# A change to a kernel

A Trainium2 kernel in raw Bass. Each change is traced through the code before it is run; then its result is given, and at the end why.

## The inputs

From the reference program:

~~~python
D_MODEL = 1024
BATCH = 1
SEQ = 1024
DEPTH = 1
N_META = 16
EPS = 1e-6
MLA_HEADS = 8
Q_LORA_RANK = 384
KV_LORA_RANK = 256
QK_NOPE_DIM = 128
QK_ROPE_DIM = 64
V_HEAD_DIM = 128
MLA_WIDTH = MLA_HEADS * V_HEAD_DIM
ROPE_THETA = 10000.0
Q_BLOCK = 128
HGRN_KEY_DIM = 128
HGRN_HEADS = D_MODEL // HGRN_KEY_DIM
HGRN_VAL_DIM = D_MODEL // HGRN_HEADS
HGRN_K_WIDTH = HGRN_HEADS * HGRN_KEY_DIM
HGRN_V_WIDTH = HGRN_HEADS * HGRN_VAL_DIM
CHUNK = 64
SUB_CHUNK = 16
N_SUB = CHUNK // SUB_CHUNK
HGRN_PAD = CHUNK - N_META
D_FF = -(-8 * D_MODEL // (3 * 256)) * 256
IN_SIZES = [Q_LORA_RANK, KV_LORA_RANK, QK_ROPE_DIM,
            HGRN_K_WIDTH, HGRN_K_WIDTH, HGRN_K_WIDTH, HGRN_V_WIDTH, HGRN_V_WIDTH,
            D_MODEL, D_MODEL]
IN_WIDTH = int(sum(IN_SIZES))
IN_SPLIT = [int(v) for v in np.cumsum(IN_SIZES)[:-1]]
kernel_name = "hybrid_mla_hgrn2_gated_encoder"
_drawn_inputs = setup_inputs
def setup_inputs(seed: int = 0) -> dict:
    key = jax.random.key(seed)
    ks = jax.random.split(key, 20)
    f32 = jnp.float32
    nrm = lambda k, shape, fan_in: jax.random.normal(k, shape, f32) * fan_in ** -0.5
    gain = lambda k, shape: 1.0 + 0.02 * jax.random.normal(k, shape, f32)
    return {
        "x": jax.random.normal(ks[0], (BATCH, SEQ, D_MODEL), f32),
        "meta_tokens": jax.random.normal(ks[1], (N_META, D_MODEL), f32),
        "g_mix_pre": gain(ks[2], (DEPTH, D_MODEL)),
        "w_in": nrm(ks[3], (DEPTH, D_MODEL, IN_WIDTH), D_MODEL),
        "g_cq": gain(ks[4], (DEPTH, Q_LORA_RANK)),
        "g_ckv": gain(ks[5], (DEPTH, KV_LORA_RANK)),
        "w_uq": nrm(ks[6], (DEPTH, Q_LORA_RANK, MLA_HEADS * (QK_NOPE_DIM + QK_ROPE_DIM)), Q_LORA_RANK),
        "w_ukv": nrm(ks[7], (DEPTH, KV_LORA_RANK, MLA_HEADS * (QK_NOPE_DIM + V_HEAD_DIM)), KV_LORA_RANK),
        "lb_logits": 0.1 * jax.random.normal(ks[8], (DEPTH + 1, 2, HGRN_K_WIDTH), f32),
        "g_hgrn": gain(ks[9], (DEPTH, HGRN_VAL_DIM)),
        "w_o": nrm(ks[10], (DEPTH, D_MODEL, D_MODEL), D_MODEL),
        "g_mix_post": gain(ks[11], (DEPTH, D_MODEL)),
        "g_ffn_pre": gain(ks[12], (DEPTH, D_MODEL)),
        "w_gate": nrm(ks[13], (DEPTH, D_MODEL, D_FF), D_MODEL),
        "w_up": nrm(ks[14], (DEPTH, D_MODEL, D_FF), D_MODEL),
        "w_down": nrm(ks[15], (DEPTH, D_FF, D_MODEL), D_FF),
        "g_ffn_post": gain(ks[16], (DEPTH, D_MODEL)),
    }
def setup_inputs(seed=0):
    import zlib
    import numpy as np
    out = dict(_drawn_inputs(seed))
    spreads = {}
    factors = {'meta_tokens': 2.798,
     'g_cq': 8.0,
     'g_ckv': 8.0,
     'lb_logits': 22.475,
     'g_hgrn': 25.128,
     'g_mix_post': 3.428,
     'g_ffn_pre': 3.474,
     'g_ffn_post': 17.473}
    for name, (base, spread) in spreads.items():
        noise = np.random.default_rng([zlib.crc32(name.encode()), seed]).standard_normal(out[name].shape)
        drawn = base * np.exp(spread * noise) if base else spread * noise
        out[name] = __import__('jax').numpy.asarray(drawn.astype(out[name].dtype))
    for name, factor in factors.items():
        out[name] = (out[name] * factor).astype(out[name].dtype)
    return out
~~~

## The kernel

This version passes the check below. Parts that the changes do not touch are left out, as marked.

~~~python
from contextlib import ExitStack
import numpy as np
import concourse.bass as bass
from concourse import mybir
F32 = mybir.dt.float32
F32R = mybir.dt.float32r
U32 = mybir.dt.uint32
ACT = mybir.ActivationFunctionType
ALU = mybir.AluOpType
AX = mybir.AxisListType
P = 128
D = 1024
SEQ = 1024
META = 16
L = SEQ + META
# ... lines 16 to 19 left out
KT = D // P
HEADS = 8
# ... lines 22 to 30 left out
HALF = 512
GC = HALF // CH
TT = SEQ // P
# ... lines 34 to 36 left out
class At:
    def __init__(self, base, j=None, step=1):
        self.base, self.j, self.step = base, j, step
    def count(self, per, k, lag=0):
        n = (self.base - lag) * per + k
        return n if self.j is None else self.j * (per * self.step) + n
    def index(self):
        return self.base if self.j is None else self.j * self.step + self.base
class Signal:
    def __init__(self, sem, per):
        self.sem, self.per = sem, per
    def wait(self, eng, at, k, lag=0):
        n = at.count(self.per, k, lag)
        if at.j is None and n <= 0:
            return
        assert at.j is not None or n > 0
        eng.wait_ge(self.sem, n)
# ... lines 54 to 57 left out
class Weights:
# ... lines 59 to 63 left out
        self.hi, self.lo = (sb(f"w_{n}", [P, 2 * KT * P], F32R) for n in ("hi", "lo"))
        self.sem_in = [Signal(t.sem(f"w_in{i}"), 3 * 16) for i in range(2)]
        self.hi_done, self.lo_done = Signal(t.sem("w_hi_done"), 6), Signal(t.sem("w_lo_done"), 6)
# ... lines 67 to 70 left out
    def blocks(self):
        return [[x[:, i * KT * P:(i + 1) * KT * P].rearrange("p (k m) -> p k m", k=KT) for i in range(2)]
                for x in (self.raw, self.hi, self.lo)]
# ... lines 74 to 76 left out
def normalize_and_values(nc, t, hn_hi, hn_lo, weights):
    with ExitStack() as c:
        def sb(name, shape, dt=F32):
            return c.enter_context(nc.sbuf_tensor(name, shape, dt))
# ... lines 81 to 94 left out
        bank = [c.enter_context(nc.psum_tensor(f"n_bank{i}", [P, HALF], F32)) for i in range(BANKS)]
        sum_bank = c.enter_context(nc.psum_tensor("n_sums", [P, HALF], F32))
        sem = t.sem
# ... lines 98 to 120 left out
        with nc.Block() as block:
            @block.sync
            def _(sp):
# ... lines 124 to 142 left out
                for n, (part, tile) in enumerate(units):
                    rows = P if tile < TT else META
# ... lines 145 to 153 left out
            def _(act):
# ... lines 155 to 176 left out
                def evict(n):
                    part, tile = units[n]
                    rows = P if tile < TT else META
# ... lines 180 to 305 left out
            def _(pe):
# ... lines 307 to 312 left out
                def token_sums():
                    pe.wait_ge(consts_in, 16)
                    pe.wait_ge(added, KT - 1)
                    for tile in range(UNITS):
                        rows = P if tile < TT else META
# ... lines 318 to 362 left out
        self.after = [sum(len(x) for x in chunks[:s + 1]) for s in range(6)]
# ... lines 364 to 393 left out
def hgrn_heads(nc, t, hn_hi, hn_lo, weights):
    with ExitStack() as c:
        def sb(name, shape, dt=F32):
            return c.enter_context(nc.sbuf_tensor(name, shape, dt))
        w_raw, w_hi, w_lo, w_in, w_hi_done, w_lo_done = weights.of_blocks()
# ... lines 399 to 420 left out
        bank = [c.enter_context(nc.psum_tensor(f"h_bank{i}", [P, HALF], F32)) for i in range(8)]
# ... lines 422 to 458 left out
        with nc.Block() as block:
            @block.sync
            def _(sp):
                def load(p, s):
                    w_hi_done.wait(sp, p, s - 1)
                    w_lo_done.wait(sp, p, s - 1)
                    sp.dma_start(w_raw[s % 2][:], dram_block(t.d["w_hgrn"], p.index() * 6 + s)
                                 ).then_inc(w_in[s % 2].sem, 16)
# ... lines 467 to 502 left out
            def _(act):
# ... lines 504 to 552 left out
                def weight_hi(p, s):
                    w_in[s % 2].wait(act, p, 16 * (s // 2 + 1))
                    proj_done.wait(act, p, projections(p).after[s - 2] if s >= 2 else 0)
                    act.copy(w_hi[s % 2][:], w_raw[s % 2][:]).then_inc(w_hi_done.sem, 1)
# ... lines 557 to 734 left out
            def _(pe):
                def turn(h, i):
                    if i == 0:
                        ends_done.wait(pe, h, 1)
                        ends_copied.wait(pe, h, 5, lag=1)
                        kept.wait(pe, h, 2, lag=1)
                        pe.matmul(ends_bank[0:META, 0:P], ends[FWD][:, SEQ:L], t.const("ident"), start=True,
                                  stop=True).then_inc(ends_turned.sem, 1)
                        return
                    dd, g = TURNS[i - 1]
                    ends_done.wait(pe, h, dd + 1)
                    ends_copied.wait(pe, h, i)
                    for u in range(GC):
                        a = (g * GC + u) * CH
                        last = pe.transpose(ends_bank[:, u * P:(u + 1) * P], ends[dd][:, a:a + CH],
                                            t.const("ident"))
                    last.then_inc(ends_turned.sem, 1)
# ... lines 752 to 853 left out
class Latents:
    def __init__(self, t, weights, memory, semaphores):
        def sb(name, shape, dt=F32):
            return memory.enter_context(t.nc.sbuf_tensor(name, shape, dt))
        def signal(name, per):
            return Signal(semaphores.enter_context(t.nc.semaphore(name)), per)
        self.mixed_first = sb("mixed_first", [P, KT, HALF])
# ... lines 861 to 865 left out
        self.kr = {"hi": sb("kr_hi", [P, LP], F32R)}
        with ExitStack() as place:
            self.kr["lo"] = place.enter_context(t.nc.sbuf_tensor("kr_lo", [P, LP], F32R))
# ... lines 869 to 872 left out
        self.weights = (*(x[0] for x in weights.blocks()),
                        signal("aw_in", 16), signal("aw_hi_done", 1), signal("aw_lo_done", 1))
def latents(nc, t, lat):
    with ExitStack() as c:
        def sb(name, shape, dt=F32):
            return c.enter_context(nc.sbuf_tensor(name, shape, dt))
# ... lines 879 to 883 left out
        TILES = [("ckv", 0), ("ckv", 1), ("cq", 0), ("cq", 1), ("cq", 2)]
# ... lines 885 to 889 left out
        hi, lo = ({n: lat.parts[n, x] for n in ("ckv", "cq")} for x in ("hi", "lo"))
        turned = sb("kr_turned", [P, L])
        bank = [c.enter_context(nc.psum_tensor(f"l_bank{i}", [P, HALF], F32)) for i in range(8)]
        sum_banks = {"cq": bank[3:5], "ckv": bank[5:8]}
        sem = t.sem
        w_in, table_in = [sem(f"lw_in{i}") for i in range(2)], sem("table_in")
        w_hi_done, w_lo_done = sem("lw_hi_done"), sem("lw_lo_done")
# ... lines 897 to 905 left out
        with nc.Block() as block:
            @block.sync
            def _(sp):
# ... lines 909 to 914 left out
                for n, (half, tile) in enumerate(units):
                    rows = P if tile < TT else META
# ... lines 917 to 931 left out
            def _(act):
                def weight_hi(b):
                    act.wait_ge(w_in[b], 16)
                    act.copy(w_hi[b][:], w_raw[b][:]).then_inc(w_hi_done, 1)
# ... lines 936 to 946 left out
                def value_copy(u):
                    rows = P if units[u][1] < TT else META
# ... lines 949 to 993 left out
                    dve.tensor_tensor(lat.kr["lo"][:, key_at(a, w)], bank[x][:, 0:w],
                                      lat.kr["hi"][:, key_at(a, w)].bitcast(F32), ALU.subtract
                                      ).then_inc(lo_done["kr"], 1)
# ... lines 997 to 1022 left out
def attention_heads(nc, t, weights, lat, used):
    with ExitStack() as c:
        def sb(name, shape, dt=F32):
            return c.enter_context(nc.sbuf_tensor(name, shape, dt))
        rec = [sb(f"rec{i}", [P, HALF]) for i in range(2)]
        mixed_second = sb("mixed_second", [P, HALF])
# ... lines 1029 to 1031 left out
        w_raw, w_hi, w_lo, w_in, w_hi_done, w_lo_done = lat.weights
# ... lines 1033 to 1037 left out
        TILES, QS = TT + 1, HALF // P
# ... lines 1039 to 1041 left out
        v_raw = t.raw[:, QS * L:QS * L + TILES * P].rearrange("p (k m) -> p k m", k=TILES)
        v = {(x, i): sb(f"v_{x}{i}", [P, TILES, P], F32R) for x in both_parts for i in range(2)}
        q_swapped = t.raw[:, QS * L + TILES * P:QS * L + TILES * P + HALF]
        prob = [t.raw[:, 0:QS * L].rearrange("p (j k) -> p j k", j=QS), sb("prob1", [P, QS, L])]
        RING = 3
        turned_hi = [sb(f"prob_hi{i}", [P, HALF], F32R) for i in range(RING)]
# ... lines 1048 to 1055 left out
        s_bank = [c.enter_context(nc.psum_tensor(f"a_scores{i}", [P, 2 * HALF], F32)) for i in range(2)]
        bank = [c.enter_context(nc.psum_tensor(f"a_bank{i}", [P, HALF], F32)) for i in range(4)]
        tail_bank, turn_bank, o_bank = bank[0], bank[1:3], bank[3]
# ... lines 1059 to 1062 left out
        PIECES = [keys_of[0], nope_of[0], keys_of[1], keys_of[2], nope_of[1]]
# ... lines 1064 to 1067 left out
        LATE = {0: turn_bank[0], 1: turn_bank[1]}
        SWAPS = [slice(i * ROPE // 2, (i + 1) * ROPE // 2) for i in range(4)]
        ROWS = [slice(b * ROPE, (b + 1) * ROPE) for b in range(2)]
        def even(p):
            return p is not None and p.base % 2 == 0
        def pair(p):
            return At(p.base // 2, p.j, 1)
        def pieces(p, which):
# ... lines 1076 to 1081 stand in the diff
            return LATE[1][:] if begins(p) and half else ROPE_BANKS[half]
        def tail_of(x, i, j):
            if begins(x) and i == 0 and j % 2:
                return o_bank[:, 0:TAIL]
            return tail_bank[:, j % 2 * TAIL:(j % 2 + 1) * TAIL]
        def after(p):
            return At(p.base + 1, p.j, p.step)
# ... lines 1089 to 1093 left out
        v_in, v_hi_done, v_lo_done = signal("av_in", 48), signal("av_hi_done", 1), signal("av_lo_done", 1)
# ... lines 1095 to 1098 left out
        head_done, s_done = signal("s_head_done", 2 * QS), signal("s_done", 2 * QS)
        top_done, shift_done = signal("top_done", 4 * QS), signal("shift_done", 2 * QS)
        exp_done, sum_done, inv_done, p_done = (signal(n, 2 * QS) for n in ("exp_done", "sum_done", "inv_done",
                                                                            "p_done"))
        turn_done, p_hi, p_lo, pv_done = (signal(n, 2 * TILES) for n in ("turn_done", "p_hi", "p_lo", "pv_done"))
        gated, mix_done = signal("gated", 2), signal("mix_done", 2)
# ... lines 1105 to 1110 stand in the diff
            with eng.Fori(0, HEADS // 2 - 1) as j:
                both(At(2, j, 2), At(1, j, 2))
                both(At(3, j, 2), At(2, j, 2))
            both(None, At(HEADS - 1))
# ... lines 1115 to 1118 left out
        with nc.Block() as block:
            @block.sync
            def _(sp):
                for s in used:
                    sp.sem_clear(s)
                def both(p, h):
                    if p is not None:
                        v_hi_done.wait(sp, p, 1, lag=1)
                        v_lo_done.wait(sp, p, 1, lag=1)
                        if p.j is None and p.base == 0:
# ... lines 1129 to 1132 left out
                        sp.dma_start(v_raw[:, 0:TT, :], t.d_mv[:, 0:TT, bass.ts(hp, P)]).then_inc(v_in.sem, 16)
                        for rows in META_ROWS:
                            sp.dma_start(v_raw[rows, TT, :], t.d_mv[0:META, TT, bass.ts(hp, P)]
# ... lines 1136 to 1141 stand in the diff
                            sp.dma_start(gate[i][:], dram_head(t.d_ga, hh)[:, cols]).then_inc(gate_in[i].sem, 16)
                            sp.dma_start(rec[i][:], dram_head(t.d_r, hh)[:, cols]).then_inc(gate_in[i].sem, 16)
                    if p is not None:
                        w_hi_done.wait(sp, p, 1)
                        w_lo_done.wait(sp, p, 1)
                        n = width_of(after(p))
                        sp.dma_start(w_raw[:, 0:n, :], dram_block(t.d["w_head"], p.index() + 1)[:, 0:n, :]
                                     ).then_inc(w_in.sem, 16)
                    if p is not None and h is not None:
                        mix_done.wait(sp, h, 2)
                        sp.dma_start(dram_head(t.d_mixed, hh), mixed_second[:]).then_inc(mixed_out.sem, 16)
                iterations(sp, both)
            @block.gpsimd
            def _(pool):
                pool.memset(minus_scale[:], -SM_SCALE).then_inc(cleared, 1)
                pool.wait_ge(cleared, 1)
                pool.memset(v_raw[:, TT, :], 0.0).then_inc(cleared, 1)
                pool.wait_ge(cleared, 2)
                pool.wait_ge(turns_in, 32)
                def weights(at, k):
                    w_hi_done.wait(pool, at, k)
                    n = width_of(after(at))
                    pool.tensor_tensor(w_lo[:, 0:n, :], w_raw[:, 0:n, :], w_hi[:, 0:n, :].bitcast(F32), ALU.subtract
                                       ).then_inc(w_lo_done.sem, 1)
# ... lines 1166 to 1175 left out
                def values(p):
                    par = p.base % 2
                    v_hi_done.wait(pool, p, 1)
                    pool.tensor_tensor(v["lo", par][:], v_raw, v["hi", par][:].bitcast(F32), ALU.subtract
                                       ).then_inc(v_lo_done.sem, 1)
                def both(p, h):
                    for which, (cur, nxt) in enumerate(segments(p, h)):
                        if even(p):
                            if h is not None:
                                mix_done.wait(pool, h, which)
# ... lines 1186 to 1189 left out
                        if p is not None:
                            if (which == 0) == (h is not None):
                                values(p)
                            else:
                                weights(p, 2)
                        if cur is not None and (p is not None or cur[1] == 0):
                            x, i = cur
                            gated.wait(pool, x, i + 1)
# ... lines 1198 to 1203 stand in the diff
                def weights(at, k):
                    w_in.wait(act, at, 16 * k)
# ... lines 1206 to 1208 left out
                    act.copy(w_hi[:, 0:n, :], w_raw[:, 0:n, :]).then_inc(w_hi_done.sem, 1)
                def piece(p, i):
                    name, _, _, _, a, w, _ = PIECES[i]
                    src = piece_bank(p, i)
                    if name == "k":
                        par = p.base % 2
                        piece_done.wait(act, p, i + 1)
                        s_done.wait(act, p, 0, lag=1)
                        act.copy(k_nope["hi", par][:, key_at(a, w)], src[:, 0:w]).then_inc(piece_hi.sem, 1)
                        return
                    half = a // HALF
                    s_done.wait(act, p, (half + 1) * QS, lag=1)
                    piece_done.wait(act, p, i + 1)
                    act.copy(q_nope["hi", half][:], src).then_inc(piece_hi.sem, 1)
                def raw_rope(p, half):
# ... lines 1224 to 1226 left out
                    act.copy(q_raw[:], rope_bank(p, half)).then_inc(rope_raw.sem, 1)
                def rope_high(p, half, b):
                    rope_added.wait(act, pair(p), half + 1)
                    s_done.wait(act, p, (half + 1) * QS, lag=2 - b)
                    act.copy(q_rope[b, half][ROWS[b], :], q_turned[ROWS[b], :]).then_inc(rope_hi.sem, 1)
                def values(p):
# ... lines 1233 to 1235 left out
                    act.copy(v["hi", par][:], v_raw).then_inc(v_hi_done.sem, 1)
                def softmax(nxt, j):
# ... lines 1238 to 1240 left out
                    turn_done.wait(act, x, (i + 1) * TILES, lag=1)
                    act.activation(prob[i][:, j, 0:HEAD], s_bank[j % 2][:, 0:HEAD], ACT.Exp,
                                   bias=shift[i][:, j:j + 1], scale=SM_SCALE, accum_out=sums[i][:, j:j + 1])
                    act.activation(prob[i][:, j, HEAD:L], tail_of(x, i, j), ACT.Exp,
                                   bias=shift[i][:, j:j + 1], scale=SM_SCALE,
                                   accum_out=sums_tail[i][:, j:j + 1]).then_inc(exp_done.sem, 1)
                def high(cur, k):
                    h, i = cur
                    e = i * TILES + k
                    turn_done.wait(act, h, e + 1)
                    pv_done.wait(act, h, e + 1 - RING)
                    rows = TURNED if k == TT else slice(0, P)
                    act.copy(turned_hi[k % RING][rows, :], turn_bank[k % 2][rows, :]).then_inc(p_hi.sem, 1)
                act.preload_act_table_set("natural_log_exp_and_others")
                def split_high(k):
                    if k == 0:
                        piece_done.wait(act, At(HEADS - 1), NP_)
                    mix_done.wait(act, At(k), 1)
                    act.copy(lat.mixed_parts["hi"][:, k, :], lat.mixed_first[:, k, :]).then_inc(first_hi, 1)
                def segment(cur, nxt, p, which):
                    last = p is None
                    if p is not None:
                        for i in pieces(p, which):
                            if i == ROPE_PIECE:
                                raw_rope(p, which)
# ... lines 1266 to 1270 left out
                    for j in range(QS):
                        if cur is not None:
                            high(cur, 2 * j + 2)
                            if j in (1, 2) and even(p):
                                rope_high(p, which, j - 1)
                            if 2 * j + 3 < TILES:
# ... lines 1277 to 1279 left out
                        if j == 1 and p is not None:
                            if which == 0:
                                values(p)
                            else:
# ... lines 1284 to 1289 stand in the diff
                        piece(p, i)
                    rope_high(p, 0, 0)
                    rope_high(p, 0, 1)
                    raw_rope(p, 1)
                    for j in range(QS):
                        softmax((p, 0), j)
                        if j == 1:
                            piece(p, NP_ - 1)
                            weights(p, 2)
# ... lines 1299 to 1310 left out
            def _(dve):
                def piece(p, i):
# ... lines 1313 to 1315 left out
                    if name == "k":
                        par = p.base % 2
                        dve.tensor_tensor(k_nope["lo", par][:, key_at(a, w)], src[:, 0:w],
                                          k_nope["hi", par][:, key_at(a, w)].bitcast(F32),
                                          ALU.subtract).then_inc(piece_read.sem, 1)
                        return
                    half = a // HALF
                    dve.tensor_tensor(q_nope["lo", half][:], src, q_nope["hi", half][:].bitcast(F32),
                                      ALU.subtract).then_inc(piece_read.sem, 1)
# ... lines 1325 to 1344 left out
                def find_shift(nxt, j):
# ... lines 1346 to 1348 left out
                    s_done.wait(dve, x, e + 1)
# ... lines 1350 to 1355 left out
                def normalize(nxt, j):
# ... lines 1357 to 1365 left out
                    dve.tensor_scalar(prob[i][:, j, :], prob[i][:, j, :], inv[i][:, col], None, ALU.mult
                                      ).then_inc(p_done.sem, 1)
                def low(cur, k):
                    h, i = cur
                    p_hi.wait(dve, h, i * TILES + k + 1)
                    rows, out = slice(0, P), turned_lo[k % RING][:]
                    if k == TT:
                        rows, out = TURNED, turned_hi[k % RING][LOWS, :]
                    dve.tensor_tensor(out, turn_bank[k % 2][rows, :], turned_hi[k % RING][rows, :].bitcast(F32),
                                      ALU.subtract).then_inc(p_lo.sem, 1)
                def split_low(k):
                    dve.wait_ge(first_hi, k + 1)
                    dve.tensor_tensor(lat.mixed_parts["lo"][:, k, :], lat.mixed_first[:, k, :],
                                      lat.mixed_parts["hi"][:, k, :].bitcast(F32), ALU.subtract).then_inc(first_lo, 1)
                def segment(cur, nxt, p, which):
                    last = p is None
                    if p is not None:
                        for i in pieces(p, which):
# ... lines 1384 to 1387 left out
                    if even(p):
                        rope_by_cos(p, which)
                    elif p is not None and which == 0 and not begins(cur[0]):
                        rope_low(cur[0], 1, 1)
# ... lines 1392 to 1397 stand in the diff
                        if cur is not None:
                            low(cur, 2 * j + 2)
                        if nxt is not None:
                            find_shift(nxt, j)
                        if cur is not None and 2 * j + 3 < TILES:
                            low(cur, 2 * j + 3)
                        if nxt is not None and j:
                            normalize(nxt, j - 1)
                        if nxt is not None and j == QS - 1:
# ... lines 1407 to 1413 stand in the diff
                        pv_done.wait(dve, h, (i + 1) * TILES)
                        gate_in[i].wait(dve, h, 32)
                        if i:
                            mixed_out.wait(dve, h, 16, lag=1)
                        dve.tensor_tensor(mixed(h, i), o_bank[:].unsqueeze(1), gate[i][:].unsqueeze(1), ALU.mult
                                          ).then_inc(gated.sem, 1)
                        if even(p) and which == 0:
# ... lines 1421 to 1452 left out
            def _(pe):
                def project(p, i):
                    _, first_w, n, of, a, w, _ = PIECES[i]
                    if i == 0:
                        w_lo_done.wait(pe, p, 1)
                        exp_done.wait(pe, p, QS - 1, lag=1)
                    elif i == 2:
                        piece_read.wait(pe, p, 1)
                    elif i == 3:
                        exp_done.wait(pe, p, QS, lag=1)
                    elif i == 4 and not begins(p):
                        exp_done.wait(pe, p, 2 * QS - 1, lag=1)
# ... lines 1465 to 1474 left out
                def project_rope(p, half):
                    w_lo_done.wait(pe, p, 1)
                    if not begins(p):
                        if half:
                            exp_done.wait(pe, p, 2 * QS - 1, lag=1)
# ... lines 1480 to 1498 left out
                def score_head(nxt, j, p):
                    x, i = nxt
                    exp_done.wait(pe, x, i * QS + j - 1)
# ... lines 1502 to 1518 left out
                    if j == 0:
                        rope_lo.wait(pe, pair(x), 2 * i + x.base % 2 + 1)
# ... lines 1521 to 1523 left out
                def score_tail(nxt, j, p):
                    x, i = nxt
                    exp_done.wait(pe, x, j - 1 if begins(x) and i == 0 else i * QS + j)
                    if j == 0 and p is not None:
                        piece_read.wait(pe, p, 4)
                    part = (tail_of(x, i, j), HEAD, TAIL)
                    nope_terms(nxt, j, *part)
# ... lines 1531 to 1537 stand in the diff
                    a = k * P if k < TT else LAST
# ... lines 1539 to 1545 stand in the diff
                    h, i = cur
                    par = h.base % 2
                    if k == 0:
                        v_lo_done.wait(pe, h, 1)
                        gated.wait(pe, h, i)
                        if begins(h) and i == 0:
                            exp_done.wait(pe, h, QS)
                    p_lo.wait(pe, h, i * TILES + k + 1)
                    if k == TT:
                        pe.matmul(o_bank[:], v["hi", par][:, k, :], turned_hi[k % RING][:], start=False, stop=False)
                        pe.matmul(o_bank[:], v["lo", par][:, k, :], turned_hi[k % RING][:], start=False, stop=True
                                  ).then_inc(pv_done.sem, 1)
# ... lines 1558 to 1564 stand in the diff
                                project_rope(p, which)
                            else:
                                project(p, i)
# ... lines 1568 to 1570 left out
                    if cur is not None:
                        turn(cur, 0)
                        turn(cur, 1)
                    for j in range(QS):
# ... lines 1575 to 1598 left out
                def both(p, h):
                    if h is None:
                        begin(p)
                        return
# ... lines 1603 to 1610 stand in the diff
        def shared(*tensors):
            with ExitStack() as place:
                return [place.enter_context(nc.sbuf_tensor(n, shape, dt)) for n, shape, dt in tensors]
        MP_ = KT // 2
        DIRECT = 4
        PAIRS = (FT - DIRECT) // 2
        MATS = 2 * PAIRS
# ... lines 1618 to 1625 left out
        in_first = {x: sb(f"ffn_in0_{x}", [P, KT, HALF], F32R) for x in ("hi", "lo")}
# ... lines 1627 to 1633 left out
        in_second = {x: sb(f"ffn_in1_{x}", [P, KT, HALF], F32R) for x in ("hi", "lo")}
# ... lines 1635 to 1638 left out
        t_parts = {x: sb(f"t_{x}", [P, 4, MP_, HALF], F32R) for x in ("hi", "lo")}
        bank = [c.enter_context(nc.psum_tensor(f"f_bank{i}", [P, HALF], F32)) for i in range(8)]
# ... lines 1641 to 1680 left out
        y = [n[0], n[1]]
        y_square = [silu, prod]
# ... lines 1683 to 1690 stand in the diff
        BLOCKS = DOWN + 6 * KT
        m_in = [sem(f"m_in{i}") for i in range(2)]
# ... lines 1693 to 1737 left out
        with nc.Block() as block:
            @block.sync
            def _(sp):
                def load(b):
                    if b > 2:
                        sp.wait_ge(w_hi_done, b - 2)
                        sp.wait_ge(w_lo_done, b - 2)
                    if b < OUT_BLOCKS:
                        src = t.d["w_out"][b % KT]
                    elif b < DOWN:
                        src = t.d["w_ffn"][(b - OUT_BLOCKS) % TILES]
                    else:
                        src = t.d["w_ffn"][2 * FT + (b - DOWN) % (3 * KT)]
                    sp.dma_start(w_raw[b % 2][:], src).then_inc(w_in[b % 2], 16)
# ... lines 1752 to 1770 left out
                def load_hidden(s, g):
                    if s == 0:
                        if g in (1, 2):
                            sp.wait_ge(w_used, 2 * TILES)
# ... lines 1775 to 1791 left out
                def store(s, m, n):
                    if s:
                        sp.wait_ge(last_added["dve"], sum(k not in BY_POOL + BY_PE for k in range(m + n)))
                        sp.wait_ge(last_added["pool"], sum(k in BY_POOL for k in range(m + n)))
                        sp.wait_ge(last_added["act"], sum(k in BY_PE for k in range(m + n)))
# ... lines 1797 to 1804 stand in the diff
                for i in range(2):
# ... lines 1806 to 1812 stand in the diff
                    if b == 6:
                        sp.wait_ge(m_lo, KT)
                    if 6 <= b < 10:
                        load_x(0, 2 * (b - 6), 2)
                    elif b in (12, 13):
                        store_h(0, MP_ * (b - 12))
                for first in (0, MP_):
                    load_x(1, first, MP_)
                for b in range(OUT_BLOCKS, DOWN):
                    load(b)
# ... lines 1823 to 1831 left out
                sp.wait_ge(w_hi_done, DOWN - 1)
                sp.wait_ge(w_lo_done, DOWN - 1)
# ... lines 1834 to 1908 left out
            def _(act):
                def weight_hi(b):
                    act.wait_ge(w_in[b % 2], 16 * ((b + 1) // 2))
                    if 2 <= b < OUT_BLOCKS + 2:
                        act.wait_ge(o_done, b - 1)
                    elif b >= OUT_BLOCKS + 2:
                        act.wait_ge(w_used, b - 1 - OUT_BLOCKS)
                    if b == DOWN:
                        act.wait_ge(hid_lo, 8)
                    act.copy(w_hi[b % 2][:], w_raw[b % 2][:]).then_inc(w_hi_done, 1)
# ... lines 1919 to 1954 left out
                def t_hi(count, i):
# ... lines 1956 to 1958 left out
                    act.copy(t_parts["hi"][:, i], t_raw[i]).then_inc(t_hi_done, 1)
                def product_hi(mat, i):
# ... lines 1961 to 1967 left out
                    act.copy(set_hi[:, i], product_source(mat, i)).then_inc(set_hi_done, 1)
                def copy_first(mat):
# ... lines 1970 to 1972 left out
                    act.copy(p1[:], bank_of(mat, 0)[:]).then_inc(p1_copied, 1)
# ... lines 1974 to 1981 left out
                def hidden_hi(s, f):
# ... lines 1983 to 1991 left out
                    elif before in LAST_OF_BLOCK:
                        act.wait_ge(w_used, 2 * TILES + 3 * (KT - 1) + before // KT + 1)
                    else:
                        act.wait_ge(hid_free, before + 1 - before // KT)
                    act.copy(hidden("hi", s, f), hidden_raw(s, f)).then_inc(hid_hi, 1)
                def result(s, m):
                    e = s * KT + m
                    act.wait_ge(w_used, 2 * TILES + 3 * e + 3)
                    if e < 2 * KT - 1:
                        act.copy(y[s][:, m, :], y_bank[m % 2][:]).then_inc(y_copied, 1)
# ... lines 2002 to 2004 left out
                    if e == 2 * KT - 1:
                        act.copy(y[s][:, m, :], y_bank[m % 2][:]).then_inc(y_copied, 1)
                def copy_last(i):
                    act.wait_ge(in_bank, i + 1)
                    act.copy(y[1][:, BY_PE[i], :], result_banks[i][:]).then_inc(last_added["act"], 1)
                def inverse_rms(s):
# ... lines 2011 to 2013 left out
                    act.activation(rs_bank[:], sum_bank[:], ACT.Ln, bias=t.gain("eps", 0), scale=1.0 / D
                                   ).then_inc(rs_done, 1)
# ... lines 2016 to 2022 stand in the diff
                    projected(b)
                    if b in (2, 3):
                        for k in range(MP_):
                            mixed_hi((b - 2) * MP_ + k)
# ... lines 2027 to 2030 left out
                weight_hi(KT + 7)
# ... lines 2032 to 2142 left out
            def _(dve):
                def mixed_lo(k):
                    dve.wait_ge(m_hi, k + 1)
                    dve.tensor_tensor(in_second["lo"][:, k, :], mixed_raw[:, k, :], in_second["hi"][:, k, :].bitcast(F32),
                                      ALU.subtract).then_inc(m_lo, 1)
# ... lines 2148 to 2163 left out
                    dve.tensor_tensor(ffn_in[s]["lo"][:, m, :], n[s][:, m, :], ffn_in[s]["hi"][:, m, :].bitcast(F32),
                                      ALU.subtract).then_inc(n_lo, 1)
# ... lines 2166 to 2170 left out
                def weight_lo_out(b):
                    dve.wait_ge(w_hi_done, b)
                    dve.tensor_tensor(w_lo[b % 2][:], w_raw[b % 2][:], w_hi[b % 2][:].bitcast(F32),
                                      ALU.subtract).then_inc(w_lo_done, 1)
# ... lines 2175 to 2183 left out
                def make_t(count, out, a, b):
                    if count > 1:
                        dve.wait_ge(t_made, count - 1)
                    dve.tensor_tensor(out, a, b, ALU.subtract).then_inc(t_made, 1)
                def t_lo(count, i):
                    dve.wait_ge(t_hi_done, count)
                    dve.tensor_tensor(t_parts["lo"][:, i], t_raw[i], t_parts["hi"][:, i].bitcast(F32), ALU.subtract
                                      ).then_inc(t_lo_done, 1)
                def combine(mat):
# ... lines 2193 to 2199 left out
                    dve.tensor_tensor(s2, s1, a11, ALU.subtract).then_inc(combined, 1)
                    dve.tensor_tensor(s3, a11, a21, ALU.subtract).then_inc(combined, 1)
                    dve.wait_ge(combined, 4 * mat + 2)
                    dve.tensor_tensor(s4, a12, s2, ALU.subtract).then_inc(combined, 1)
# ... lines 2204 to 2212 left out
                    dve.tensor_tensor(hidden("lo", s, f), hidden_raw(s, f), hidden("hi", s, f).bitcast(F32), ALU.subtract
                                      ).then_inc(hid_lo, 1)
                def weight_lo_down(b):
                    dve.wait_ge(w_hi_done, b)
                    if b == DOWN:
                        dve.wait_ge(hid_lo, 12)
                    dve.tensor_tensor(w_lo[b % 2][:], w_raw[b % 2][:], w_hi[b % 2][:].bitcast(F32),
                                      ALU.subtract).then_inc(w_lo_done, 1)
# ... lines 2221 to 2233 left out
                def finish(m):
                    scale(0, m)
# ... lines 2236 to 2248 stand in the diff
                    residual(0, m)
                    if m in (0, 4, 7):
                        weight_lo_out(KT + 2 + (0, 4, 7).index(m))
                for m in range(KT):
                    add_square(m, h_square[m])
                    if m == 3:
                        weight_lo_out(KT + 5)
                weight_lo_out(KT + 6)
                weight_lo_out(KT + 7)
# ... lines 2258 to 2360 left out
                end = MATS - 1
# ... lines 2362 to 2411 left out
            def _(pe):
# ... lines 2413 to 2449 left out
                def multiply(mat, i):
                    pe.wait_ge(set_lo_done, PRODUCTS * mat + i + 1)
                    if mat == 0:
                        if i == 0:
                            pe.wait_ge(h_rs, 4)
                        elif i >= 4:
                            pe.wait_ge(prod_done if i == 5 else silu_done, TILES - (i < 6))
                    elif mat == 1 and i == 0:
                        pe.wait_ge(prod_done, TILES)
                    elif i == 1:
                        pe.wait_ge(p1_copied, mat)
                    elif i:
                        pe.wait_ge(taken, 6 * (mat - 1) + i - 1)
                    elif mat >= 2:
                        pe.wait_ge(taken, 6 * (mat - 1))
                    x = operand[i]
                    for k in range(MP_):
                        last = three(pe, bank_of(mat, i)[:], set_hi[:, i, k, :], set_lo[:, i, k, :], x["hi"][:, k, :],
                                     x["lo"][:, k, :], k == 0, k == MP_ - 1)
                    last.then_inc(product, 1)
# ... lines 2470 to 2533 left out
    def sem(self, name):
        handle = self.sems.enter_context(self.nc.semaphore(name))
        self.taken.append(handle)
        return handle
# ... lines 2538 to 2563 left out
def bass_hybrid_encoder_layer(nc, d, out):
    with ExitStack() as ctx:
# ... lines 2566 to 2581 left out
        ctx.enter_context(nc.sbuf_tensor("to_row", [P, 40], F32))
        weights = Weights(nc, t, lambda name, shape, dt: ctx.enter_context(nc.sbuf_tensor(name, shape, dt)))
        with nc.sbuf_tensor("raw", [P, RAW], F32) as raw:
            t.raw = raw
            with nc.sbuf_tensor("hn_hi", [P, KT, LP], F32R) as hi, nc.sbuf_tensor("hn_lo", [P, KT, LP], F32R) as lo, \
                    nc.sbuf_tensor("values_h", [P, TT + 1, P], F32) as t.values_h:
# ... lines 2588 to 2628 left out
    a["w_out"] = tiles(w_o[0], KT, KT)
# ... lines 2630 to 2638 left out
        np.full((P, 1), EPS, np.float32)], axis=1)
# ... lines 2640 to 2654 left out
~~~

## The check

Each version is built for the chip and then run in the instruction-level simulator with its race detector on. The run must end, and the outputs must be finite and agree with the reference within bounds. A version can fail by a data race, a semaphore race, a deadlock, NaN or inf, wrong values, a read of memory that it has not written, or a refusal by the build. The simulator fills memory that was never written with NaN and refuses most reads of bytes that still belong to an earlier tile.

## Change 1, to the kernel above

~~~diff
--- before.py
+++ after.py
@@ -1076,6 +1076,14 @@
             return [i for i in OF_SEGMENT[which] if i != ROPE_PIECE or even(p)]
         def begins(p):
             return p.j is None and p.base == 0
+        def turn_banks(cur):
+            h, i = cur
+            if h.j is None and h.base == HEADS - 1 and i:
+                return [x[:] for x in turn_bank] + [x[:, n * HALF:(n + 1) * HALF] for x in s_bank for n in range(2)]
+            return [x[:] for x in turn_bank]
+        def turned(cur, k):
+            of = turn_banks(cur)
+            return of[k % len(of)]
         def piece_bank(p, i):
             return LATE[0][:] if begins(p) and i == NP_ - 1 else PIECES[i][-1]
         def rope_bank(p, half):
@@ -1105,6 +1113,8 @@
         gate_in = [signal(f"gate_in{i}", 32) for i in range(2)]
         mixed_out = signal("mixed_out", 16)
         first_hi, first_lo = t.sem("mixed_first_hi"), t.sem("mixed_first_lo")
+        out_in, out_hi_done, out_lo_done = (t.sem(f"out_weight_{n}") for n in ("in", "hi", "lo"))
+        out_raw, (out_hi, out_lo) = v_raw[:, 0:KT, :], (x[1] for x in weights.blocks()[1:])
         def iterations(eng, both):
             both(At(0), None)
             both(At(1), At(0))
@@ -1136,6 +1146,10 @@
                                          ).then_inc(v_in.sem, 16)
                     if h is not None:
                         hh = h.index()
+                        if p is None:
+                            v_hi_done.wait(sp, h, 1)
+                            v_lo_done.wait(sp, h, 1)
+                            sp.dma_start(out_raw, t.d["w_out"][1]).then_inc(out_in, 16)
                         for i in range(2):
                             mix_done.wait(sp, h, i + 1, lag=1)
                             cols = slice(i * HALF, (i + 1) * HALF)
@@ -1198,6 +1212,10 @@
                             gate_in[i].wait(pool, x, 32)
                             pool.tensor_tensor(mixed(x, i), mixed(x, i), rec[i][:].unsqueeze(1), ALU.add
                                                ).then_inc(mix_done.sem, 1)
+                        if p is None and which:
+                            pool.wait_ge(out_hi_done, 1)
+                            pool.tensor_tensor(out_lo, out_raw, out_hi.bitcast(F32), ALU.subtract
+                                               ).then_inc(out_lo_done, 1)
                 iterations(pool, both)
             @block.scalar
             def _(act):
@@ -1284,6 +1302,10 @@
                                 weights(p, 2)
                         if last:
                             split_high(which * QS + j)
+                            if which and j == 1:
+                                act.wait_ge(out_in, 16)
+                                s_done.wait(act, At(HEADS - 1), 2 * QS)
+                                act.copy(out_hi, out_raw).then_inc(out_hi_done, 1)
                 def begin(p):
                     raw_rope(p, 0)
                     for i in range(NP_ - 1):
@@ -1392,6 +1414,8 @@
                     if cur is not None:
                         low(cur, 0)
                         low(cur, 1)
+                    if last and which:
+                        split_low(QS - 1)
                     for j in range(QS):
                         if nxt is not None:
                             find_top(nxt, j)
@@ -1407,7 +1431,7 @@
                             normalize(nxt, j)
                         if even(p) and j == 0:
                             rope_add(p, which)
-                        if last:
+                        if last and (which or j < QS - 1):
                             split_low(which * QS + j)
                     if cur is not None:
                         h, i = cur
@@ -1531,7 +1555,7 @@
                     rope_terms(nxt, j, *part).then_inc(s_done.sem, 1)
                 def turn(cur, k):
                     h, i = cur
-                    p_lo.wait(pe, h, i * TILES + k - 1)
+                    p_lo.wait(pe, h, i * TILES + max(k + 1 - len(turn_banks(cur)), -1))
                     if begins(h) and i == 0 and k < 2:
                         piece_read.wait(pe, h, NP_)
                         rope_raw.wait(pe, pair(h), 2)
@@ -1539,7 +1563,7 @@
                     for j in range(QS):
                         if k == 0:
                             p_done.wait(pe, h, i * QS + j + 1)
-                        last = pe.transpose(turn_bank[k % 2][:, j * P:(j + 1) * P], prob[i][:, j, a:a + P],
+                        last = pe.transpose(turned(cur, k)[:, j * P:(j + 1) * P], prob[i][:, j, a:a + P],
                                             t.const("ident"))
                     last.then_inc(turn_done.sem, 1)
                 def multiply(cur, k, p=None):
@@ -1558,7 +1582,18 @@
                         return
                     three(pe, o_bank[:], v["hi", par][:, k, :], v["lo", par][:, k, :],
                           turned_hi[k % RING][:], turned_lo[k % RING][:], k == 0, False).then_inc(pv_done.sem, 1)
+                def end(cur):
+                    ahead = len(turn_banks(cur)) - 1
+                    for k in range(ahead):
+                        turn(cur, k)
+                    for k in range(TILES):
+                        multiply(cur, k)
+                        if k + ahead < TILES:
+                            turn(cur, k + ahead)
                 def segment(cur, nxt, p, which):
+                    if p is None and nxt is None:
+                        end(cur)
+                        return
                     if p is not None:
                         for i in pieces(p, which):
                             if i == ROPE_PIECE:
@@ -1603,8 +1638,8 @@
                     for which, (cur, nxt) in enumerate(segments(p, h)):
                         segment(cur, nxt, p, which)
                 iterations(pe, both)
-    return mixed_out.sem, mixed_second, rec[1]
-def output_and_ffn(nc, t, weights, mixed_first, mixed_out, last_mixed, last_rec):
+    return mixed_out.sem, mixed_second, rec[1], (out_in, out_hi_done, out_lo_done)
+def output_and_ffn(nc, t, weights, mixed_first, mixed_out, last_mixed, last_rec, of_first_block):
     with ExitStack() as c:
         def sb(name, shape, dt=F32):
             return c.enter_context(nc.sbuf_tensor(name, shape, dt))
@@ -1683,8 +1718,8 @@
         h2 = [[four(((2, 3), (0, 1))[s][m // 4])[:, m % 4, :] for m in range(KT)] for s in range(2)]
         y_bank, sum_bank, rs_bank = bank[6:8], bank[0], bank[1]
         sem = t.sem
-        w_in = [sem(f"fw_in{i}") for i in range(2)]
-        w_hi_done, w_lo_done, w_used = sem("fw_hi_done"), sem("fw_lo_done"), sem("fw_used")
+        odd_in, w_hi_done, w_lo_done = of_first_block
+        w_in, w_used = [sem("fw_in"), odd_in], sem("fw_used")
         OUT_BLOCKS = 2 * KT
         TILES = 2 * DIRECT
         DOWN = OUT_BLOCKS + 2 * TILES
@@ -1797,8 +1832,8 @@
                     else:
                         sp.wait_ge(out_added, m + n)
                     sp.dma_start(t.out[:, m:m + n, s * HALF:(s + 1) * HALF], y[s][:, m:m + n, :]).then_inc(stored, 16)
-                load(1)
                 load(2)
+                load(3)
                 sp.wait_ge(last_mix_done, 1)
                 sp.dma_start(t.d_mixed[HEADS - 1], last_mixed[:]).then_inc(mixed_out, 16)
                 sp.wait_ge(mixed_out, 16 * HEADS)
@@ -1806,7 +1841,6 @@
                     src = t.d_mixed[i * MP_:(i + 1) * MP_].rearrange("k p n -> p k n")
                     sp.dma_start(mixed_raw[:, i * MP_:(i + 1) * MP_, :], src).then_inc(m_in[i], 16)
                     if i == 0:
-                        load(3)
                         load(4)
                 for b in range(5, OUT_BLOCKS):
                     load(b)
@@ -2016,7 +2050,6 @@
                     act.wait_ge(rs_done, 2 * s + 1)
                     act.activation(rs_bank[:], rs_bank[:], ACT.Exp, scale=-0.5).then_inc(rs_done, 1)
                 act.preload_act_table_set("natural_log_exp_and_others")
-                weight_hi(1)
                 beside = {0: (0, 1), 1: (2, 3), 2: (4, 5), 3: (6, 7)}
                 for b in range(KT + 5):
                     weight_hi(b + 2)
@@ -2236,13 +2269,12 @@
                     dve.wait_ge(f_scaled, m + 1)
                     dve.tensor_tensor(y[0][:, m, :], y[0][:, m, :], h2[0][m], ALU.add).then_inc(out_added, 1)
                 dve.tensor_tensor(last_mixed[:], last_mixed[:], last_rec[:], ALU.add).then_inc(last_mix_done, 1)
-                weight_lo_out(1)
                 clear_h_sum(0)
                 for b in range(2, KT + 2):
                     weight_lo_out(b)
-                    if b in (3, 4):
+                    if b in (4, 5):
                         for k in range(MP_):
-                            mixed_lo((b - 3) * MP_ + k)
+                            mixed_lo((b - 4) * MP_ + k)
                 dve.wait_ge(o_rs, 2)
                 for m in range(KT):
                     dve.wait_ge(x_in, 16 * (m // 2 + 1))
~~~

### Trace

1. The hunks in order.
- `turn_banks` and `turned` are added. For `At(HEADS - 1)` with `i` = 1 the list is two `turn_bank` banks plus four halves of `s_bank`; otherwise it is the two.
- Semaphores `out_in`, `out_hi_done` and `out_lo_done` are added, with `out_raw` in `v_raw` and `out_hi`/`out_lo` in the second weight half.
- SP loads `w_out[1]` into `out_raw`. Pool makes `out_lo`. ACT makes `out_hi` at `which` = 1, `j` = 1.
- DVE moves `split_low(3)` to the start of the last segment.
- PE `turn` gets a new `p_lo` count and writes `turned(cur, k)`.
- PE `end(cur)` replaces the last segment's body.
- `output_and_ffn` takes over the three semaphores. Load, `weight_hi(1)`, `weight_lo_out(1)` and `mixed_lo` are reordered or dropped.

2. Bank list. For head 7, `i` = 1: index 0 and 1 are `turn_bank[0]` and `turn_bank[1]`, 2 and 3 are the halves of `s_bank[0]`, 4 and 5 those of `s_bank[1]`. Each half is 512 fp32, 2 KiB, one PSUM bank. With `TILES` = 9, `k % 6` gives 0,1,2,3,4,5,0,1,2. PE tiles 2 to 5 and 8 therefore land in `s_bank`, and tiles 6 and 7 in `turn_bank[0]` and `[1]`.

3. Are the score banks free by then? `turn(cur, 0)` waits `p_done` for `i * QS + j + 1`, up to 8. That is `normalize` of the last query tile, which needs the exponentials, and `exp_done` follows both reads of `s_bank`. Turn 2 follows turn 0 on PE, so its writes land after those reads. This closes on `p_done.wait(pe, h, i * QS + j + 1)`.

4. The `p_lo` count in `turn`. For two banks, `k + 1 - 2` = `k - 1`, the old number. For six: `k` = 0 to 4 give -1, so 9 - 1 = 8; `k` = 5 gives 9; `k` = 6 gives 10; `k` = 7 gives 11; `k` = 8 gives 12. Tile 0 writes `turn_bank[0]`, last used by tile 8 of segment 0, whose `low` is count 9. PE's final multiply of segment 0 waits `p_lo` for 0 + 8 + 1 = 9, provided it precedes `end`; its call is in left-out lines. Count 10 before tile 6 means that `low` of tile 0 is done, which frees index 0 only if index 0 is read for tile 0 alone.

5. Who reads the turned tiles, and from which bank? ACT `high` has `act.copy(turned_hi[k % RING][rows, :], turn_bank[k % 2][rows, :])`. DVE `low` has `turn_bank[k % 2][rows, :]` as its source. Neither line stands in any hunk: the ACT hunks touch only the `last` branch and later text, and the DVE hunks touch only `split_low`. Both readers still use two banks.

6. By hand for `i` = 1. PE issues turns 0 to 4, multiply 0, turn 5, multiply 1, turn 6, multiply 2, turn 7.
- `k` = 0, 1: written and read in `turn_bank[0]`, `turn_bank[1]`; they agree.
- `k` = 2: PE writes `s_bank[0][:, 0:HALF]`. ACT waits `turn_done` 9 + 3 = 12, then copies `turn_bank[0]`, which holds tile 0.
- `k` = 3: PE writes the other half of `s_bank[0]`; ACT copies `turn_bank[1]`, holding tile 1.
- `k` = 4: PE writes `s_bank[1]`; ACT copies `turn_bank[0]` again.
- `k` = 8: PE writes `s_bank[0]`; ACT reads `turn_bank[0]`, holding tile 6.
The wrong tiles' probabilities then multiply the values of tiles 2 to 5 and 8. Those would be wrong finite values in the second half of head 7.

7. Is anything ordering turn 6 against the reads of `turn_bank[0]` for tiles 2 and 4? Turn 6 waits `p_lo` 10, and PE's preceding multiply 1 waited `p_lo` 9 + 1 + 1 = 11, so `low(0)` and `low(1)` are done. `high(2)` needs `turn_done` 12 and `pv_done` 9 + 2 + 1 - 3 = 9, both met early; `low(2)` comes after it. Nothing in turn 6 waits for either.
For tile 4, `high(4)` waits `turn_done` 14 and `pv_done` 9 + 4 + 1 - 3 = 11, which is multiply 1 complete. Turn 6 is the very next PE work after multiply 1. So the ACT read of `turn_bank[0]` and the PE write of it are released by the same completion. `low(4)` reads that bank later still.
No wait joins turn 6 to `high(4)`: PE's next `p_lo` wait, 12, belongs to multiply 2, issued after turn 6. The write and the read are unordered. The Trainium skill's page on PSUM says that a TensorE write and a ScalarE read of one bank and quadrant at once raise a collision error; here they also touch the same bytes.
Turn 7 against `high(5)` on `turn_bank[1]` repeats it: turn 7 waits `p_lo` 11, and `high(5)` waits `pv_done` 12, multiply 2, which precedes turn 7.

8. Does `end` hang? Multiply 0 needs `p_lo` 10, made by DVE from `high(0)`, which needs `turn_done` 10 only. `high(3)` needs `pv_done` 10, multiply 0. ACT at `j` = 1 waits `out_in` 16 after `high(5)`. SP's load needs only `v_hi_done` and `v_lo_done` for head 7, not anything from this segment. No cycle.

9. Early block 1 in the attention. `out_raw` overwrites `v_raw` tiles 0 to 7 after `v_hi_done.wait(sp, h, 1)` and `v_lo_done.wait(sp, h, 1)`, the two readers. `out_hi` waits `s_done` for all of head 7, so score products that might use that memory are done; what else lies there is in left-out lines. Pool's subtraction waits `out_hi_done` 1, which ACT raises after `out_in`. For the last round, Pool's gated add is skipped at `cur[1]` = 1, so the subtraction has no further wait.

10. `split_low`. Segment 0 does `k` = 0, 1, 2; the last segment does 3 first and then 4 to 7. `first_hi` 4 comes from ACT's `split_high(3)` in segment 0, so no cycle.

11. Output counts. `w_hi_done` and `w_lo_done` enter at 1 and `odd_in` at 16. `weight_hi(2)` waits `w_in[0]` 16, from load 2; `weight_hi(3)` waits `w_in[1]` 32, from 16 plus load 3. `weight_lo_out(2)` waits `w_hi_done` 2. `load(3)` waits 1 and 1, already met by block 1. DVE's `mixed_lo` at `b` = 4 follows `weight_hi(4)`, issued by ACT in its trip 2, and `mixed_hi` follows in trips 2 and 3. `b == 6` waits `m_lo` 8, reached after trip 5 on DVE, whose block 5 SP has loaded already. The counts close.

12. Weighing. The output stage and the handover show no fault in the printed lines. The readers `high` and `low` were not moved to `turned(cur, k)`. That gives wrong values in the end, and before that an unordered PE write (turns 6 and 7) against ACT and DVE reads of the same two banks. The race exists on every schedule, since no semaphore orders the pair, and `high(4)` and turn 6 are released together. The race detector meets it during the run, before outputs are compared. The forecast is a data race, with wrong values as the second possibility.

Verdict before the run: it fails with a data race (chance of passing: 2 in 100).

### Result

The version failed with a data race.

~~~text
PsumBankConflict: PSUM bank conflict (core 0): Activation READ(a_bank1) and the earlier DVE READ(a_bank1) both use PSUM bank 5, partitions 0-31, and nothing orders them: the earlier instruction is DVE instruction #1431 and engine Activation is only synchronized with DVE instructions through #1429.
Prior Instruction I-7151 : DVE TensorTensor wait:S[p_hi]>=136 out=[dt.float32r@prob_lo0_set:[[512, 128], [1, 512]]] in=[dt.float32@a_bank1_set:[[512, 128], [1, 512]], dt.float32@prob_hi0_set:[[512, 128], [1, 512]]] op=AluOpType.subtract  update:S[p_lo]++1
Current Instruction I-6279 : ACT TensorCopy wait:S[pv_done]>=135 out=[dt.float32r@prob_hi2_set:[[512, 128], [1, 512]]] in=[dt.float32@a_bank1_set:[[512, 128], [1, 512]]]  update:S[p_hi]++1
~~~

## Trying a fix

Step 5 found it: both readers keep `turn_bank[k % 2]`. In the message, `pv_done` 135 = 126 + 12 - 3 belongs to ACT's `high(2)`, and `p_hi` 136 to DVE's `low(0)`; both read `a_bank1`, `turn_bank[0]`. Both need `turned(cur, k)`.

~~~diff
--- before.py
+++ after.py
@@ -1269,5 +1269,5 @@
                     pv_done.wait(act, h, e + 1 - RING)
                     rows = TURNED if k == TT else slice(0, P)
-                    act.copy(turned_hi[k % RING][rows, :], turn_bank[k % 2][rows, :]).then_inc(p_hi.sem, 1)
+                    act.copy(turned_hi[k % RING][rows, :], turned(cur, k)[rows, :]).then_inc(p_hi.sem, 1)
                 act.preload_act_table_set("natural_log_exp_and_others")
                 def split_high(k):
@@ -1394,5 +1394,5 @@
                     if k == TT:
                         rows, out = TURNED, turned_hi[k % RING][LOWS, :]
-                    dve.tensor_tensor(out, turn_bank[k % 2][rows, :], turned_hi[k % RING][rows, :].bitcast(F32),
+                    dve.tensor_tensor(out, turned(cur, k)[rows, :], turned_hi[k % RING][rows, :].bitcast(F32),
                                       ALU.subtract).then_inc(p_lo.sem, 1)
                 def split_low(k):
~~~

Writer and readers now share one bank choice. `high(2)` reads a half of `s_bank[0]`, and `high(6)` returns to `turn_bank[0]` only after turn 6, which waits for `low(0)` through `p_lo`. Earlier segments keep their two banks. Reads of `s_bank` come after turn 0's `p_done` wait. The remaining risk is a second fault in the early weight block or its handover, where some lines are left out; a pass is likelier. Chance of passing: 80 in 100.

The patched version passed the check.

The pass confirms that the shared `turned(cur, k)` closes the race in the simulator, and that nothing behind it, the early weight block and its handover included, fails there; the patched version was not run on a chip. It cures the fault: writer and both readers use one bank map. It adds no wait and gives up no part of the change. Neither hunk was tested alone.

## Why change 1 failed

The rule comes from the message and the Trainium skill's page on PSUM: two engines on one bank and quadrant have to be ordered, reads against reads included. That page reports an error and wrong data from such reads, so a chip is exposed too (not run). Before the change, turn 2 waited for `low` of tile 0, and `high` of tile 2 waited for turn 2, which kept their reads apart. With the new count turn 2 no longer waits for `low` of tile 0.

The trace in hindsight. The forecast of a data race was right, and steps 5 and 6 decided it: the readers stayed on two banks.

The reported pair was missed. Step 7 says of `high(2)` that its waits are "both met early" but never sets it against `low(0)` on DVE; step 12 ranks "an unordered PE write (turns 6 and 7)" as the race, while the message names an ACT read against a DVE read. The turn 6 and turn 7 pairs follow from the printed waits but appear in no message.

Step 8 is false in "needs `turn_done` 10 only": `high(0)` also waits for `pv_done` 9 + 1 - 3 = 7, already met. Step 5 is false in "the DVE hunks touch only `split_low`": another DVE hunk drops `weight_lo_out(1)` and moves `mixed_lo`, but it leaves the readers alone. Step 7's "released by the same completion", repeated in step 12 as "released together", is false too: only `high(4)` waits for multiply 1 to complete, while turn 6 follows it in PE's queue with no wait but `p_lo` 10, already met. The two are unordered all the same.

The wrong tiles of step 6 were never seen in a run, since the race stopped it first; the patched version reads the right banks. Its pass bears out, for the simulator, that what steps 8 to 11 examine does not fail. Steps 3, 4, 8 and 9 leaned partly on left-out lines.

To carry over. When a change gives a producer more PSUM banks and loosens its wait, check that every reader uses the same bank map, and check the readers on different engines against each other, since the old wait may have kept their reads of one bank apart.
